# A change to a kernel

A Trainium2 kernel in Tile. Each change is traced through the code before it is run; then its result is given, and at the end why.

## The inputs

From the reference program:

~~~python
D_MODEL = 1024
BATCH = 1
SEQ = 1024
DEPTH = 1
D_MIX = D_MODEL
GROUP_WIDTH = D_MIX // 4
POOL_WINDOWS = (2, 4, 8, 16)
POOL_GROUP = GROUP_WIDTH // len(POOL_WINDOWS)
SCONV_K = 3
SSD_D_INNER = GROUP_WIDTH
SSD_HEAD_DIM = 64
SSD_HEADS = SSD_D_INNER // SSD_HEAD_DIM
SSD_GROUPS = 2
SSD_STATE = 128
SSD_CONV_K = 4
SSD_CHUNK = 128
SSD_CONV_DIM = SSD_D_INNER + 2 * SSD_GROUPS * SSD_STATE
S5_WIDTH = GROUP_WIDTH
S5_GROUP = 16
S5_GROUPS = S5_WIDTH // S5_GROUP
S5_STATE = 64
MLP_HIDDEN = 4 * D_MODEL
EPS = 1e-6
IN_SPLITS = (GROUP_WIDTH,
             GROUP_WIDTH, GROUP_WIDTH, GROUP_WIDTH,
             SSD_D_INNER, SSD_CONV_DIM, SSD_HEADS,
             S5_WIDTH)
D_IN_PROJ = sum(IN_SPLITS)
IN_SPLIT_IDX = tuple(int(v) for v in np.cumsum(IN_SPLITS)[:-1])
kernel_name = "hymba_style_pool_conv_ssd_s5_hybrid"
f32 = jnp.float32
_first_inputs = setup_inputs
_narrow_inputs = setup_inputs
~~~

## The kernel

This version passes the check below. Parts that the changes do not touch are left out, as marked.

~~~python
import math
from contextlib import ExitStack
import numpy as np
import concourse.bass as bass
import concourse.tile as tile
from concourse import mybir
from concourse._compat import with_exitstack
F32 = mybir.dt.float32
F32R = mybir.dt.float32r
BF16 = mybir.dt.bfloat16
I32 = mybir.dt.int32
AF = mybir.ActivationFunctionType
ALU = mybir.AluOpType
ADD, SUB, MUL = ALU.add, ALU.subtract, ALU.mult
D = 1024
S = 1024
NB = 8
P = 128
EPS = 1e-6
MAGIC = 12582912.0
LOG2E = 1.4426950408889634
LN2_HI = 0.693145751953125
LN2_LO = math.log(2.0) - LN2_HI
TWO_PI = 2.0 * math.pi
PI_1 = 6.28125
PI_2 = 0.001934051513671875
PI_3 = TWO_PI - PI_1 - PI_2
NEG = -1.0e30
BUFS = {"u": 16, "x": 8, "m": 4, "g5": 3, "s": 8, "t": 8}
_PK = [
    ("ident", 128), ("winv", 2), ("corr", 32),
    ("nw", 8), ("nw2", 8), ("ada_b", 48), ("bw", 8),
    ("scw", 6), ("cvw", 24), ("cvb", 6), ("psc", 2), ("glub", 2),
    ("dtb", 4), ("ssdr", 4), ("are", 8), ("aim", 8), ("lst", 8), ("alog", 4),
    ("mle", 128), ("bre", 128), ("bim", 128), ("cre", 128), ("cim", 128), ("dmat", 128),
]
_OFF = {}
_n = 0
for _k, _w in _PK:
    _OFF[_k] = (_n, _w)
    _n += _w
NPK = _n
@with_exitstack
def body(ctx: ExitStack, tc: tile.TileContext, x, c, pk, adaT, w_x, w_s5, w_z, w_pl, w_gl, w_in, w_out, w1, w2, fnw, out):
    nc = tc.nc
    V, A, PE, G, SY = nc.vector, nc.scalar, nc.tensor, nc.gpsimd, nc.sync
    const = ctx.enter_context(tc.tile_pool(name="const", bufs=1))
    sm = ctx.enter_context(tc.tile_pool(name="sm", bufs=1))
    gp = ctx.enter_context(tc.tile_pool(name="gp", bufs=1))
    wp = ctx.enter_context(tc.tile_pool(name="wp", bufs=1))
    pp = ctx.enter_context(tc.tile_pool(name="pp", bufs=4, space=bass.MemoryType.PSUM))
    dr = ctx.enter_context(tc.tile_pool(name="dr", bufs=1, space=bass.MemoryType.DRAM))
    def gran(name, dt=F32, tag="m"):
        return gp.tile([P, 1024], dt, tag=tag, name=name, bufs=BUFS[tag])
    def half(name, dt=F32, tag="s"):
        return gp.tile([P, 512], dt, tag=tag, name=name, bufs=BUFS[tag])
    def bank(name, tag="ms"):
        return pp.tile([P, 512], F32, tag=tag, name=name)
    def small(name, w):
        return sm.tile([P, w], F32, tag=name, name=name)
    def f(t):
        return t.bitcast(F32)
    H = (slice(0, 512), slice(512, 1024))
    first = _OFF["mle"][0]
    pkt = const.tile([P, first], F32, tag="pkt", name="pkt")
    pk2 = const.tile([P, NPK - first], F32, tag="pk2", name="pk2")
    def pv(name, lo=0, hi=None):
        o, w = _OFF[name]
        t, o = (pkt, o) if o < first else (pk2, o - first)
        return t[:, o + lo:o + (w if hi is None else hi)]
    c_row = gran("c_row", tag="u")
    SY.dma_start(out=c_row[0:1, :], in_=c)
    SY.dma_start(out=pkt, in_=pk[:, 0:first])
    ident = pv("ident")
    one = const.tile([P, 1], F32, tag="one", name="one")
    G.memset(one, 1.0)
    xt = [gran(f"x{tb}", tag="x") for tb in range(NB)]
    def load_x(tbs):
        for tb in tbs:
            SY.dma_start(out=xt[tb], in_=x[tb * P:(tb + 1) * P, :])
    load_x(range(4))
    def load_w(src, name):
        t = wp.tile([P, 1024], F32, tag="ws", name=f"ws_{name}", bufs=2)
        SY.dma_start(out=t, in_=src)
        return t
    def split_w(t, name):
        hi = wp.tile([P, 1024], F32R, tag="w", name=f"wh_{name}", bufs=8)
        lo = wp.tile([P, 1024], F32R, tag="w", name=f"wl_{name}", bufs=8)
        with tc.high_priority():
            A.copy(out=hi, in_=t)
            V.tensor_tensor(out=lo, in0=t, in1=f(hi), op=SUB)
        return hi, lo
    _cnt = [0]
    arena = {}
    def new_arena(name):
        arena["t"], arena["o"] = [half(f"{name}{i}") for i in range(2)], 0
        for t in arena["t"]:
            V.memset(t[:, 0:1], 0.0)
    def tmp(w):
        o = arena["o"]
        if o // 512 != (o + w - 1) // 512:
            o = 512
        arena["o"] = o + w
        return arena["t"][o // 512][:, o % 512:o % 512 + w]
    def tt(a, b, op, o=None, eng=None):
        if o is None:
            o = tmp(a.shape[1])
        (eng or V).tensor_tensor(out=o, in0=a, in1=b, op=op)
        return o
    def tsc(a, s1, op0, s2=None, op1=None, o=None):
        if o is None:
            o = tmp(a.shape[1])
        if op1 is None:
            V.tensor_scalar(out=o, in0=a, scalar1=s1, scalar2=None, op0=op0)
        else:
            V.tensor_scalar(out=o, in0=a, scalar1=s1, scalar2=s2, op0=op0, op1=op1)
        return o
    def stt(a, s, b, op0, op1, o=None):
        if o is None:
            o = tmp(a.shape[1])
        V.scalar_tensor_tensor(out=o, in0=a, scalar=s, in1=b, op0=op0, op1=op1)
        return o
    def exp_parts(z):
# ... lines 124 to 133 left out
        ki = sm.tile([P, n], I32, tag=f"ti{_cnt[0]}", name=f"ti{_cnt[0]}")
        V.tensor_scalar(out=ki, in0=kf, scalar1=127.0, scalar2=8388608.0, op0=ADD, op1=MUL)
# ... lines 136 to 138 left out
    def s5_small():
        R = prm
# ... lines 141 to 146 left out
        V.tensor_copy(out=R["aexp"], in_=ex[:, 8:12])
        are, aim = pv("are"), pv("aim")
# ... lines 149 to 178 left out
        V.reciprocal(out=rden, in_=den)
# ... lines 180 to 187 left out
        V.tensor_copy(out=Lr[:, 8:16], in_=lre)
        V.tensor_copy(out=Li[:, 8:16], in_=lim)
# ... lines 190 to 214 left out
        def unit(c_, s_):
            tt(s_, s_, MUL, o=nt)
            tt(c_, c_, MUL, o=nt2)
            tt(nt, nt2, ADD, o=nt)
            tsc(nt, -0.5, MUL, 1.5, ADD, o=nt)
            tt(c_, nt, MUL, o=c_)
            tt(s_, nt, MUL, o=s_)
# ... lines 222 to 246 left out
        def square(c_, s_, co, so):
            stt(s_, 2.0, c_, MUL, MUL, o=so)
            stt(s_, -2.0, s_, MUL, MUL, o=co)
            tsc(co, 1.0, ADD, o=co)
            unit(co, so)
# ... lines 252 to 259 left out
        ps = bank(f"cb{h}", "pj")
        PE.matmul(ps, one[0:1, :].to_broadcast([1, P]), c_row[0:1, H[h]], start=True, stop=True)
        A.activation(out=cond[:, H[h]], in_=ps, func=AF.Tanh, scale=0.5)
        V.scalar_tensor_tensor(out=cond[:, H[h]], in0=cond[:, H[h]], scalar=1.0, in1=ps, op0=ADD, op1=MUL)
    mod = small("mod", 48)
    lastload = [None]
    def ada_load(s, j, tag="m"):
        t = gran(f"ada{s}_{j}", tag=tag)
        lastload[0] = SY.dma_start(out=t, in_=adaT[s * 8 + j])
        return t
    def ada_block(s, j, t):
        col = mod[:, s * 8 + j:s * 8 + j + 1]
        V.scalar_tensor_tensor(out=t, in0=t, scalar=0.5, in1=cond, op0=MUL, op1=MUL, accum_out=col)
# ... lines 273 to 277 left out
    V.tensor_scalar(out=adab1, in0=pv("ada_b"), scalar1=1.0, scalar2=None, op0=ADD)
    def modulation(s_sh, s_sc, j, mulcol, shcol, wname):
        i, k = s_sc * 8 + j, s_sh * 8 + j
        V.scalar_tensor_tensor(out=mulcol[:, j:j + 1], in0=mod[:, i:i + 1], scalar=adab1[:, i:i + 1],
                               in1=pv(wname, j, j + 1), op0=ADD, op1=MUL)
        V.tensor_tensor(out=shcol[:, j:j + 1], in0=mod[:, k:k + 1], in1=pv("ada_b", k, k + 1), op=ADD)
    mhalf = small("mhalf", 1)
    V.memset(mhalf, -0.5)
    def rstd_of(ss, scale, eps, name):
        n = ss.shape[1]
        r = stat(name, n)
        G.tensor_scalar(out=r, in0=ss, scalar1=scale, scalar2=eps, op0=MUL, op1=ADD)
        G.tensor_tensor(out=r, in0=r, in1=mhalf.to_broadcast([P, n]), op=ALU.pow)
        return r
    def stat(nm, w=1):
        return sm.tile([P, w], F32, tag="stat", name=nm, bufs=8)
    def normalise(t, junk, nm):
        ss = stat(f"ss_{nm}")
        A.activation(out=junk, in_=t, func=AF.Square, accum_out=ss)
        return rstd_of(ss, 1.0 / D, EPS, f"rs_{nm}")
    def modulated_T(n, k, h, mulcol, shcol, hi, lo, nm, act, t=None):
        ps = bank(f"tp_{nm}{k}{h}")
        for t4 in range(4):
            PE.transpose(ps[:, t4 * P:(t4 + 1) * P], n[h * 4 + t4][:, k * P:(k + 1) * P], ident)
        m, b = mulcol[:, k:k + 1], shcol[:, k:k + 1]
        A.activation(out=hi[:, H[h]], in_=ps, func=AF.Identity, scale=m, bias=b)
        t = t or half(f"t32_{nm}{k}{h}")
        if act:
            A.activation(out=t, in_=ps, func=AF.Identity, scale=m, bias=b)
        else:
            V.tensor_scalar(out=t, in0=ps, scalar1=m, scalar2=b, op0=MUL, op1=ADD)
        return V.tensor_tensor(out=lo[:, H[h]], in0=t, in1=f(hi[:, H[h]]), op=SUB)
    kpad = [dr.tile([32, 4, 240], F32, tag=f"kpad{b}", name=f"kpad{b}") for b in range(2)]
# ... lines 311 to 313 left out
        G.dma_start(out=kpad[b][:, :, 0:112], in_=zt[0:32, 0:448].rearrange("p (q t) -> p q t", q=4))
    def s5_large(b):
# ... lines 316 to 323 left out
        V.tensor_scalar(out=ncim, in0=pq("cim"), scalar1=-1.0, scalar2=None, op0=MUL)
# ... lines 325 to 329 left out
        for o, src in ((bdr, bbr), (bdi, bbi)):
            o4 = o.rearrange("p (q g h) -> p q g h", q=4, g=2)
            for g2 in range(2):
                s_ = slice(64 * g2, 64 * g2 + 64)
                V.tensor_copy(out=o4[s_, :, g2, :], in_=r3(src)[s_])
        Lb = lambda t, lo: (t[:, lo * 8:lo * 8 + 64].rearrange("p (m q) -> p q m", m=8)[:, q0:q0 + 4, :]
                            .unsqueeze(3).to_broadcast([P, 4, 8, 16]))
        Bb = lambda a: r3(a).unsqueeze(2).to_broadcast([P, 4, 8, 16])
        g4 = lambda t: t.rearrange("p (q m h) -> p q m h", q=4, m=8)
        ga, gb_ = half(f"s5ta{b}"), half(f"s5tb{b}")
        WT = []
        for nm, p1, p2, op in (("r", Lr, Li, SUB), ("i", Li, Lr, ADD)):
            w_ = half(f"s5w{nm}{b}")
            tt(Bb(bbr), Lb(p1, 0), MUL, o=g4(ga))
            tt(Bb(bbi), Lb(p2, 0), MUL, o=g4(gb_))
            tt(ga, gb_, op, o=w_)
            ps = bank(f"wtp{nm}{b}")
            for q in range(4):
                PE.transpose(ps[:, q * P:(q + 1) * P], w_[:, q * P:(q + 1) * P], ident)
            wt = half(f"wT{nm}{b}", tag="t")
            A.copy(out=wt, in_=ps)
            WT.append(wt)
        CPr, CPi = half(f"cpr{b}", tag="t"), half(f"cpi{b}", tag="t")
        tt(Bb(pq("cre")), Lb(Lr, 1), MUL, o=g4(ga))
        tt(Bb(ncim), Lb(Li, 1), MUL, o=g4(gb_))
        tt(ga, gb_, ADD, o=CPr)
        tt(Bb(ncim), Lb(Lr, 1), MUL, o=g4(ga))
        tt(Bb(pq("cre")), Lb(Li, 1), MUL, o=g4(gb_))
        tt(ga, gb_, SUB, o=CPi)
        kal = half(f"kal{b}")
        ps = bank(f"kps{b}")
        for q in range(4):
            lr_, li_ = bdr[:, q * 32:q * 32 + 32], bdi[:, q * 32:q * 32 + 32]
            o = ps[0:32, q * P:(q + 1) * P]
            c16 = slice(q * 16, q * 16 + 16)
            PE.matmul(o[:, 0:16], lr_, pq("cre")[:, c16], start=True, stop=False)
            PE.matmul(o[:, 0:16], li_, ncim[:, c16], start=False, stop=True)
            PE.matmul(o[:, 16:128], lr_, CPr[:, q * P:q * P + 112], start=True, stop=False)
            PE.matmul(o[:, 16:128], li_, CPi[:, q * P:q * P + 112], start=False, stop=True)
        A.copy(out=kal[0:32, :], in_=ps[0:32, :])
        k3 = kal.rearrange("p (q t) -> p q t", q=4)
        V.tensor_tensor(out=k3[0:32, :, 0:16], in0=k3[0:32, :, 0:16], in1=r3(pq("dmat"))[0:32], op=ADD)
        T = []
        SY.dma_start(out=kpad[b][:, :, 112:240], in_=k3[0:32])
        kp = kpad[b]
        for g2 in range(2):
            t = half(f"toep{g2}{b}", tag="t")
            src = bass.AP(tensor=kp.tensor, offset=kp[g2 * 16:g2 * 16 + 16].offset,
                          ap=[[16, 8], [960, 16], [240, 4], [1, 128]])
            SY.dma_start(out=t.rearrange("p (q i) -> p q i", q=4), in_=src)
            T.append(t)
        ct, st = half(f"ct{b}", tag="t"), half(f"st{b}", tag="t")
        lo = [t[:, q0:q0 + 4, :].unsqueeze(2).to_broadcast([P, 4, 8, 16]) for t in prm["elo"]]
        hi = [t[:, q0:q0 + 4, :].unsqueeze(3).to_broadcast([P, 4, 8, 16]) for t in prm["ehi"]]
        tt(lo[0], hi[0], MUL, o=g4(ga))
        tt(lo[1], hi[1], MUL, o=g4(gb_))
        tt(ga, gb_, SUB, o=ct)
        tt(lo[0], hi[1], MUL, o=g4(ga))
        tt(lo[1], hi[0], MUL, o=g4(gb_))
        tt(ga, gb_, ADD, o=st)
        return WT, (CPr, CPi), T, (ct, st)
    def s5_half(b, tables, Vb, GT):
        WT, CP, T, (ct, st) = tables
        U = []
        for h in range(2):
            ps = bank(f"s5t{b}{h}")
            for g4 in range(4):
                g = h * 4 + g4
                PE.transpose(ps[:, g4 * P:(g4 + 1) * P], Vb[:, g * P:(g + 1) * P], ident)
            u_ = half(f"s5u{b}{h}")
            A.copy(out=u_, in_=ps)
            U.append(u_)
        ug = lambda g: U[g // 4][:, (g % 4) * P:(g % 4 + 1) * P]
        Zr, Zi, t1, t2 = (half(f"s5{n}{b}") for n in ("zr", "zi", "t1", "t2"))
        pr, pi = bank(f"s5sr{b}"), bank(f"s5si{b}")
        for q in range(4):
            for g2 in range(2):
                for w_, o in ((WT[0], pr), (WT[1], pi)):
                    PE.matmul(o[64 * g2:64 * g2 + 64, q * P:(q + 1) * P],
                              w_[:, q * P + 64 * g2:q * P + 64 * g2 + 64], ug(2 * q + g2), start=True, stop=True)
        tt(pr, ct, MUL, o=t1)
        tt(pi, st, MUL, o=t2)
        tt(t1, t2, ADD, o=Zr)
        tt(pi, ct, MUL, o=t1)
        tt(pr, st, MUL, o=t2)
        tt(t1, t2, SUB, o=Zi)
        for z in (Zr, Zi):
            for q in range(4):
                sl = slice(q * P, (q + 1) * P)
                V.tensor_tensor_scan(out=z[:, sl], data0=prm["mag8"][:, 4 * b + q:4 * b + q + 1].to_broadcast([P, P]),
                                     data1=z[:, sl], initial=0.0, op0=MUL, op1=ADD)
        q3 = lambda t: t.rearrange("p (q c) -> p q c", q=4)
        X = [half(f"s5xr{b}"), half(f"s5xi{b}")]
        for xx, a, c_, op in ((X[0], ct, st, SUB), (X[1], st, ct, ADD)):
            V.memset(q3(xx)[:, :, 0:1], 0.0)
            tt(Zr, a, MUL, o=t1)
            tt(Zi, c_, MUL, o=t2)
            last = V.tensor_tensor(out=q3(xx)[:, :, 1:128], in0=q3(t1)[:, :, 0:127], in1=q3(t2)[:, :, 0:127], op=op)
        Gs = gran(f"s5g{b}", tag="g5")
        c0 = math.sqrt(2.0 / math.pi)
        v8 = lambda t: t.rearrange("p (i e) -> p i e", i=8)
        for g2 in range(2):
            ps = bank(f"s5y{b}{g2}")
            s_ = slice(64 * g2, 64 * g2 + 64)
            for q in range(4):
                o = ps.rearrange("p (i g e) -> p i g e", i=8, g=4)[:, :, q, :]
                qs = slice(q * P, (q + 1) * P)
                PE.matmul(o, X[0][s_, qs], CP[0][s_, qs], start=True, stop=False)
                PE.matmul(o, X[1][s_, qs], CP[1][s_, qs], start=False, stop=False)
                PE.matmul(o, ug(2 * q + g2), T[g2][:, qs], start=False, stop=True)
            a_, b_ = half(f"s5sq{b}{g2}"), half(f"s5th{b}{g2}")
            A.activation(out=a_, in_=ps, func=AF.Square)
            V.tensor_scalar(out=a_, in0=a_, scalar1=0.044715 * c0, scalar2=c0, op0=MUL, op1=ADD)
            tt(a_, ps, MUL, o=b_)
            A.activation(out=b_, in_=b_, func=AF.Tanh)
            V.scalar_tensor_tensor(out=v8(Gs)[:, :, g2 * 64:(g2 + 1) * 64], in0=v8(b_), scalar=1.0, in1=v8(ps),
                                   op0=ADD, op1=MUL)
        gt3 = GT.rearrange("p (c i) -> p i c", i=8)
        for h in range(2):
            ps = bank(f"s5gp{b}{h}")
            for i4 in range(4):
                i = h * 4 + i4
                PE.transpose(ps[:, i4 * P:(i4 + 1) * P], Gs[:, i * P:(i + 1) * P], ident)
            A.copy(out=gt3[:, h * 4:(h + 1) * 4, :], in_=ps.rearrange("p (i c) -> p i c", i=4))
        return last
    def s5_glu(GT):
        ys = []
        hb = small("hglub", 2)
        glw = half("glw")
        SY.dma_start(out=glw, in_=w_gl)
        A.mul(out=hb, in_=pv("glub"), mul=0.5)
        for h in range(2):
            for mb in range(2):
                ps = bank(f"glu{mb}{h}")
                for k in range(2):
                    PE.matmul(ps, glw[:, k * 256 + mb * P:k * 256 + (mb + 1) * P], GT[k][:, H[h]],
                              start=(k == 0), stop=(k == 1))
                th = half(f"ydt{mb}{h}")
                A.activation(out=th, in_=ps, func=AF.Tanh, scale=0.25, bias=hb[:, mb:mb + 1])
                ys.append(th)
        for h in range(2):
            for mb in range(2):
                g = GT[mb][:, H[h]]
                V.scalar_tensor_tensor(out=g, in0=ys[2 * h + mb], scalar=1.0, in1=g, op0=ADD, op1=MUL)
        return [[t[:, H[h]] for h in range(2)] for t in GT]
    def proj_mm(ps, hi, lo, ub, lb, ks, halves, first, last):
        for w_, u_, a, b in ((hi, ub, True, False), (hi, lb, False, False), (lo, ub, False, True)):
            for h in halves:
                PE.matmul(ps[h], w_[:, ks], u_[:, H[h]], start=(a and first), stop=(b and last))
    between = [(s_, j) for s_ in (5, 3) for j in range(NB)]
    def ada_some(n):
        for s_, j in between[:n]:
            ada_block(s_, j, load_w(adaT[s_ * 8 + j], f"ada{s_}_{j}"))
        del between[:n]
    def proj(m, nm):
        hi, lo = split_w(load_w(w_in[m], nm), nm)
        ps = [bank(f"pj{nm}{h}", "pj") for h in range(2)]
        for k in range(NB):
            proj_mm(ps, hi, lo, uh[k], ul[k], slice(k * P, (k + 1) * P), (0, 1), k == 0, k == NB - 1)
        return ps
    NX = 6
    XAT = 8
    def ready(tbs):
        for tb in tbs:
            r = normalise(xt[tb], gran(f"j_u{tb}", tag="u" if tb < 4 else "g5"), f"u{tb}")
            V.tensor_scalar(out=xt[tb], in0=xt[tb], scalar1=r, scalar2=None, op0=MUL)
    xw = []
    def load_xw(k):
        t = wp.tile([P, 1024], F32, tag="ws", name=f"ws_x{k}", bufs=2)
        SY.dma_start(out=t[:, 0:768], in_=w_x[k])
        return t
    def split_xw(k, t):
        if k % 2 == 0:
            xw.append([(wp.tile([P, 1024], F32R, tag="w", name=f"w{n_}_x{k}", bufs=8), half(f"w{n_}_y{k}", F32R, "t"))
                       for n_ in "hl"])
        (h4, h2), (l4, l2) = xw[-1]
        e = k % 2
        for hi, lo, a, w in ((h4, l4, 0, 512), (h2, l2, 512, 256)):
            hi, lo, src = hi[:, e * w:(e + 1) * w], lo[:, e * w:(e + 1) * w], t[:, a:a + w]
            A.copy(out=hi, in_=src)
            V.tensor_tensor(out=lo, in0=src, in1=f(hi), op=SUB)
    def xw_of(k, i):
        (h4, h2), (l4, l2) = xw[k // 2]
        o = (k % 2) * (512 if i < 4 else 256) + (i % 4) * P
        return (h4, l4, o) if i < 4 else (h2, l2, o)
    ada_tag = ("m", "g5")
    uh = [gran(f"uh{k}", F32R, "u") for k in range(NB)] if False else []
    ul = []
    ready(range(4))
    xb = []
    for h in range(2):
        if h == 0:
            ps = [bank(f"pjx{i}{h}", "pj" if i < 4 else "ms") for i in range(NX)]
        for k in range(NB):
            if h == 0:
                t = load_xw(k)
                ab = [ada_load(e, k, ada_tag[e]) for e in (1, 0)]
                if k == XAT:
                    with tc.issue_after(lastload[0].ins):
                        load_x(range(4, NB))
                split_xw(k, t)
                for e in (1, 0):
                    ada_block(e, k, ab[1 - e])
                modulation(0, 1, k, amul, ash, "nw")
                uh.append(gran(f"uh{k}", F32R, "u"))
                ul.append(gran(f"ul{k}", F32R, "u"))
            elif k == 0:
                with tc.issue_after(lastload[0].ins):
                    if XAT >= NB:
                        load_x(range(4, NB))
                    SY.dma_start(out=pk2, in_=pk[:, first:])
                    plw = small("plw", 256)
                    SY.dma_start(out=plw, in_=w_pl)
                ready(range(4, NB))
            modulated_T(xt, k, h, amul, ash, uh[k], ul[k], "u", True)
            if h == 1 and k == 0:
                for i in range(NX):
                    xb.append(gran(f"xb{i}", tag="x" if i < 4 else "m"))
                    A.copy(out=xb[i][:, H[0]], in_=ps[i])
                ps = [bank(f"pjx{i}{h}", "pj" if i < 4 else "ms") for i in range(NX)]
            if h == 1:
                for e in (2, 4):
                    ada_block(e, k, ada_load(e, k, "g5"))
            for i in range(NX):
                wh, wl, o = xw_of(k, i)
                c_ = slice(o, o + P)
                PE.matmul(ps[i], wh[:, c_], uh[k][:, H[h]], start=(k == 0), stop=False)
                PE.matmul(ps[i], wh[:, c_], ul[k][:, H[h]], start=False, stop=False)
                PE.matmul(ps[i], wl[:, c_], uh[k][:, H[h]], start=False, stop=(k == NB - 1))
    for i in range(NX):
        A.copy(out=xb[i][:, H[1]], in_=ps[i])
    cvwh, cvbh = small("cvwh", 24), small("cvbh", 6)
    V.tensor_scalar(out=cvwh, in0=pv("cvw"), scalar1=0.5, scalar2=None, op0=MUL)
    V.tensor_scalar(out=cvbh, in0=pv("cvb"), scalar1=0.5, scalar2=None, op0=MUL)
    def conv_silu(i):
        cv, x_ = gran(f"cv{i}"), xb[i]
        o = x_ if i < 4 else gran(f"xa{i}", tag="x")
        A.activation(out=cv, in_=x_, func=AF.Identity, scale=cvwh[:, i * 4 + 3:i * 4 + 4], bias=cvbh[:, i:i + 1])
        for j in range(3):
            d_ = 3 - j
            V.scalar_tensor_tensor(out=cv[:, d_:], in0=x_[:, :S - d_], scalar=cvwh[:, i * 4 + j:i * 4 + j + 1],
                                   in1=cv[:, d_:], op0=MUL, op1=ADD)
        A.activation(out=o, in_=cv, func=AF.Tanh)
        V.scalar_tensor_tensor(out=o, in0=o, scalar=1.0, in1=cv, op0=ADD, op1=MUL)
        return o
    xact = [None] * NX
    for i in (4, 5):
        xact[i] = conv_silu(i)
    NS = 260
    s5w = [split_w(load_w(w_s5[i], f"s5{i}"), f"s5{i}") for i in range(3)]
    Vt = [gran(f"s5v{i}", tag="g5") for i in range(2)]
    dts = small("dts", 32)
    dtd = dr.tile([S, 4], F32, tag="dtd", name="dtd")
    uh8 = [t.rearrange("p (c j) -> p j c", j=8) for t in uh]
    ul8 = [t.rearrange("p (c j) -> p j c", j=8) for t in ul]
    for j in range(8):
        ps = bank(f"s5p{j}", "pj")
        o = ps[:, 0:NS]
        for k in range(NB):
            wh, wl = (t[:, (k % 3) * NS:(k % 3 + 1) * NS] for t in s5w[k // 3])
            PE.matmul(o, uh8[k][:, j], wh, start=(k == 0), stop=False)
            PE.matmul(o, uh8[k][:, j], wl, start=False, stop=False)
            PE.matmul(o, ul8[k][:, j], wh, start=False, stop=(k == NB - 1))
        m = 7 - j
        for b in range(2):
            v4 = Vt[b].rearrange("p (g m h) -> p g m h", g=8, m=8)
            A.copy(out=v4[:, :, m, :], in_=ps[:, b * P:(b + 1) * P].rearrange("p (g h) -> p g h", g=8))
        A.copy(out=dts[:, j * 4:(j + 1) * 4], in_=ps[:, 256:260])
    G.dma_start(out=dtd.rearrange("(c j) h -> c (j h)", j=8), in_=dts)
    dtr = small("dtr", 32)
    G.dma_start(out=dtr.rearrange("p (q h) -> p q h", q=8), in_=dtd.rearrange("(q l) h -> l q h", q=8))
    GT = Vt
    tables = s5_large(0)
    new_arena("dtar")
    r8 = lambda t: t.rearrange("p (q h) -> p q h", q=8)
    hb8 = lambda t: t.unsqueeze(1).to_broadcast([P, 8, 4])
    dtx = tmp(32)
    tt(r8(dtr), hb8(pv("dtb")), ADD, o=r8(dtx))
    nab = stt(dtx, -1.0, dtx, MUL, ALU.min)
    tk, pt = exp_parts(nab)
    ex = tt(tk, pt, ADD)
    sden = tsc(ex, 2.0, ADD)
    V.reciprocal(out=sden, in_=sden)
    sv = tt(ex, sden, MUL)
    s2 = tt(sv, sv, MUL)
    p_ = tsc(s2, 1.0 / 15.0, MUL)
    for q in (13.0, 11.0, 9.0, 7.0, 5.0, 3.0):
        stt(p_, 1.0 / q, s2, ADD, MUL, o=p_)
    p_ = stt(p_, 1.0, sv, ADD, MUL, o=p_)
    rl = tsc(dtx, 0.0, ALU.max)
    dt = stt(p_, 2.0, rl, MUL, ADD, small("dt", 32))
    adt = tmp(32)
    V.scalar_tensor_tensor(out=r8(adt), in0=r8(dt), scalar=-1.0, in1=hb8(prm["aexp"]), op0=MUL, op1=MUL)
    ah = sm.tile([P, 32], F32R, tag="adth", name="adth")
    al = sm.tile([P, 32], F32R, tag="adtl", name="adtl")
    V.tensor_copy(out=ah, in_=adt)
    V.tensor_tensor(out=al, in0=adt, in1=f(ah), op=SUB)
    mgr = const.tile([P, P], F32R, tag="mgr", name="mgr")
    oner = const.tile([P, 1], F32R, tag="oner", name="oner")
    mgb = const.tile([P, P], BF16, tag="mgb", name="mgb")
    ngb = const.tile([P, P], BF16, tag="ngb", name="ngb")
    A.activation(out=mgr, in_=pv("mle"), func=AF.Copy, scale=-1.0, bias=1.0)
    A.copy(out=oner, in_=one)
    onr = oner.to_broadcast([P, P])
    A.activation(out=mgb, in_=pv("mle"), func=AF.Copy, scale=-1.0, bias=1.0)
    A.activation(out=ngb, in_=ident, func=AF.Copy, scale=NEG)
    last = s5_half(0, tables, Vt[0], GT[0])
    with tc.issue_after(last.ins):
        last = s5_half(1, s5_large(1), Vt[1], GT[1])
    yd = s5_glu(GT)
    for i in range(4):
        xact[i] = conv_silu(i)
    xsT, BT, CT = xact[0:2], xact[2:4], xact[4:6]
    zw = [split_w(load_w(w_z[i], f"z{i}"), f"z{i}") for i in range(2)]
    sz = [gran(f"sz{i}", tag="x") for i in range(2)]
    for t2_ in range(4):
        ps = bank(f"zp{t2_}", "pj")
        for e in range(2):
            o = ps[:, e * 256:(e + 1) * 256]
            ts_ = slice((2 * t2_ + e) * P, (2 * t2_ + e + 1) * P)
            for k in range(NB):
                wh, wl = (t[:, (k % 4) * 256:(k % 4 + 1) * 256] for t in zw[k // 4])
                PE.matmul(o, uh[k][:, ts_], wh, start=(k == 0), stop=False)
                PE.matmul(o, uh[k][:, ts_], wl, start=False, stop=False)
                PE.matmul(o, ul[k][:, ts_], wh, start=False, stop=(k == NB - 1))
        t = sz[t2_ // 2][:, H[t2_ % 2]]
        A.activation(out=t, in_=ps, func=AF.Tanh, scale=0.5)
        V.scalar_tensor_tensor(out=t, in0=t, scalar=1.0, in1=ps, op0=ADD, op1=MUL)
    def row_of(s_, nm, row=None):
        col = small(f"{nm}c", 8)
        tt(mod[:, s_ * 8:s_ * 8 + 8], pv("ada_b", s_ * 8, s_ * 8 + 8), ADD, o=col)
        row = row or [gran(nm, tag="g5")]
        for h in range(2):
            ps = bank(f"{nm}{h}")
            for j in range(4):
                PE.matmul(ps[:, j * P:(j + 1) * P], col[:, h * 4 + j:h * 4 + j + 1].to_broadcast([P, P]), ident,
                          start=True, stop=True)
            o = 0
            for r in row:
                a, b = max(o, 512 * h), min(o + r.shape[1], 512 * h + 512)
                if a < b:
                    A.copy(out=r[:, a - o:b - o], in_=ps[:, a - 512 * h:b - 512 * h])
                o += r.shape[1]
        return row
    g1row = row_of(2, "g1row")[0]
    ps = bank("sfx")
    for o, l_ in ((ps[:, 0:32], mgr), (ps[:, 32:64], onr)):
        PE.matmul(o, l_, ah, start=True, stop=False)
        PE.matmul(o, l_, al, start=False, stop=True)
    sfx = small("sfxe", 64)
    A.activation(out=sfx, in_=ps[:, 0:64], func=AF.Exp)
    cdec = sfx[:, 32:64]
    dtdte = tt(dt, sfx[:, 0:32], MUL, small("dtdte", 32))
    yc = xsT
    carry = small("carry", 256)
    h4 = lambda t: t.rearrange("p (g h l) -> p g h l", g=2, h=2)
    h64 = lambda t: t.rearrange("p (h e) -> p h e", h=4)
    for q in range(8):
        cs = slice(q * P, (q + 1) * P)
        qh = slice(q * 4, (q + 1) * 4)
        b64 = lambda t: t[:, qh].unsqueeze(2).to_broadcast([P, 4, 64])
        mb = pv("mle").unsqueeze(1).to_broadcast([P, 4, P])
        R_ = []
        for src, nm in ((ah, "Rh"), (al, "Rl")):
            o = half(f"{nm}{q}", F32R)
            for hd in range(4):
                A.activation(out=o[:, hd * P:(hd + 1) * P], in_=pv("mle"), func=AF.Copy,
                             scale=f(src)[:, q * 4 + hd:q * 4 + hd + 1])
            R_.append(o)
        psd, pse, pss, pst = (bank(f"sd{n_}{q}") for n_ in "dest")
        PE.matmul(psd, mgr, R_[0], start=True, stop=False)
        PE.matmul(psd, mgr, R_[1], start=False, stop=False)
        PE.matmul(psd, ngb, mgb.unsqueeze(1).to_broadcast([P, 4, P]), start=False, stop=True)
        dec, E = half(f"dec{q}"), half(f"E{q}")
        A.activation(out=dec, in_=psd, func=AF.Exp)
        for g in range(2):
            PE.matmul(pss[:, g * P:(g + 1) * P], BT[g][:, cs], CT[g][:, cs], start=True, stop=True)
            PE.transpose(pst[:, g * P:(g + 1) * P], xsT[g][:, cs], ident)
            PE.transpose(pst[:, 256 + g * P:256 + (g + 1) * P], BT[g][:, cs], ident)
        tt(h4(dec), pss[:, 0:256].rearrange("p (g l) -> p g l", g=2).unsqueeze(2).to_broadcast([P, 2, 2, P]), MUL,
           o=h4(dec))
# ... lines 711 to 716 left out
        if q < 7:
            A.copy(out=btk, in_=pst[:, 256:512])
        if q > 0:
            PE.matmul(pse, onr, R_[0], start=True, stop=False)
            PE.matmul(pse, onr, R_[1], start=False, stop=True)
            A.activation(out=E, in_=pse, func=AF.Exp)
            for g in range(2):
                e2 = E[:, g * 256:(g + 1) * 256].rearrange("p (h l) -> p h l", h=2)
                tt(e2, CT[g][:, cs].unsqueeze(1).to_broadcast([P, 2, P]), MUL, o=e2)
        psy = bank(f"sy{q}")
        for hd in range(4):
            o, he = psy[:, hd * 64:(hd + 1) * 64], slice(hd * 64, (hd + 1) * 64)
            PE.matmul(o, dec[:, hd * P:(hd + 1) * P], xdt[:, he], start=True, stop=(q == 0))
            if q > 0:
                PE.matmul(o, E[:, hd * P:(hd + 1) * P], carry[:, he], start=False, stop=True)
        if q < 7:
# ... lines 733 to 735 left out
            if q == 0:
                A.copy(out=carry, in_=pss[:, 256:512])
            else:
                tt(h64(carry), b64(cdec), MUL, o=h64(carry))
                tt(carry, pss[:, 256:512], ADD, o=carry)
        tt(yv, psy[:, 0:256], ADD, o=yv)
        tt(yv, sz[q // 4][:, (q % 4) * 256:(q % 4 + 1) * 256], MUL, o=yv)
        ss = stat(f"ssc{q}")
        A.activation(out=xdt, in_=yv, func=AF.Square, accum_out=ss)
        r = rstd_of(ss, 1.0 / 256, 4.0 * EPS, f"rsc{q}")
        V.tensor_scalar(out=yv, in0=yv, scalar1=r, scalar2=None, op0=MUL)
        for g in range(2):
            PE.transpose(psy[:, 256 + g * P:256 + (g + 1) * P], yv[:, g * P:(g + 1) * P], ident)
            A.copy(out=yc[g][:, cs], in_=psy[:, 256 + g * P:256 + (g + 1) * P])
    def norm_of(grp, y, eps, tag):
        ps = bank(f"bss{grp}", "pj")
        sq = [gran(f"sq{grp}{b}", tag=tag) for b in range(2)]
        for h in range(2):
            for b in range(2):
                A.activation(out=sq[b][:, H[h]], in_=y[b][h], func=AF.Square)
            tt(sq[0][:, H[h]], sq[1][:, H[h]], ADD, o=sq[0][:, H[h]])
        for tb in range(NB):
            PE.matmul(ps[:, tb:tb + 1], sq[0][:, tb * P:(tb + 1) * P], one, start=True, stop=True)
        r = small(f"br{grp}", 8)
        V.tensor_scalar(out=r, in0=ps[:, 0:8], scalar1=1.0 / 256, scalar2=eps, op0=MUL, op1=ADD)
        G.tensor_tensor(out=r, in0=r, in1=mhalf.to_broadcast([P, 8]), op=ALU.pow)
# ... lines 762 to 764 left out
        ps = proj(b, f"pl{b}")
# ... lines 766 to 768 left out
        def slide(o, i_, n, lo, hi):
            A.copy(out=o[lo:hi, 0:n], in_=i_[lo:hi, 0:n])
            tt(i_[lo:hi, n:], i_[lo:hi, :S - n], ADD, o=o[lo:hi, n:])
# ... lines 772 to 782 left out
        V.scalar_tensor_tensor(out=w_, in0=w_, scalar=pv("winv", b, b + 1), in1=v, op0=MUL, op1=SUB)
        return w_
    def pool_mix(b, w_):
        y = [half(f"ya{b}{h}", tag="t") for h in range(2)]
        for h in range(2):
            ps = bank(f"pm{b}{h}", "pj")
            PE.matmul(ps, plw[:, b * P:(b + 1) * P], w_[:, H[h]], start=True, stop=True)
            A.activation(out=y[h], in_=ps, func=AF.Copy, scale=pv("psc", b, b + 1))
        ya.append(y)
# ... lines 792 to 796 left out
        ps = proj(6 + b, f"gh{b}")
        for h in range(2):
            tt(qv[:, H[h]], ps[h], MUL, o=qv[:, H[h]])
        A.activation(out=cv, in_=qv, func=AF.Copy, scale=pv("scw", b * 3 + 2, b * 3 + 3))
# ... lines 801 to 815 left out
    for b in range(2):
        ps = proj(2 + b, f"gb{b}")
# ... lines 818 to 820 left out
        yb.append(y)
    def prepare(grp, y, last=False):
        yh, yl = [], []
        for b in range(2):
# ... lines 825 to 864 left out
        SY.dma_start(out=t, in_=x[tb * P:(tb + 1) * P, :])
# ... lines 866 to 875 left out
    hd = [dr.tile([P, D], F32, tag=f"hd{tb}", name=f"hd{tb}") for tb in range(NB)]
    KQ = NB // 2
    RTAG = {"11": "u", "21": "u", "22": "u", "T4": "u", "T1": "x", "T2": "x", "T3": "m", "12": "m"}
    vop = {}
    vx = {}
    def operand(e, j):
        if (e, j) not in vop:
            vop[e, j] = gran(f"v{e}_{j}", F32R, RTAG[e])
        t = vop[e, j]
        return t[:, H[0]], t[:, H[1]]
    def split_half(hi, lo, t):
        A.copy(out=hi, in_=t)
        V.tensor_tensor(out=lo, in0=t, in1=f(hi), op=SUB)
# ... lines 889 to 918 left out
    def to_v(tb):
        if "t" not in junk:
            junk["t"] = gran("junk", tag="g5")
        r = normalise(ht[tb], junk["t"], f"v{tb}")
        SY.dma_start(out=hd[tb], in_=ht[tb])
        nv[tb] = gran(f"nv{tb}", tag="m") if tb < 4 else ht[tb]
        V.tensor_scalar(out=nv[tb], in0=ht[tb], scalar1=r, scalar2=None, op0=MUL)
        if tb % 4 == 3:
            v_half(tb // 4)
    NP = 16
    SE = ("11", "12", "22", "S1", "S2", "S3", "S4")
    spill = {(e, i): dr.tile([P, 1024], F32, tag=f"sp{e}_{i}", name=f"sp{e}_{i}") for e in SE for i in range(NP // 2)}
    def keep(e, n, t):
        SY.dma_start(out=spill[e, n // 2][:, H[n % 2]], in_=t)
    def squared(c, src=None):
        A.activation(out=c, in_=c if src is None else src, func=AF.Relu)
        A.activation(out=c, in_=c, func=AF.Square)
    def keep_sums(n, c):
        a11, a12, a21, a22 = c["11"], c["21"], c["12"], c["22"]
        s3, s2, s4 = (half(f"s{e}_{n}", tag="sts"[e - 2]) for e in (3, 2, 4))
        tt(a11, a21, SUB, o=s3)
        tt(a21, a22, ADD, o=a21)
        tt(a21, a11, SUB, o=s2)
        tt(a12, s2, SUB, o=s4)
        for e, t in (("11", a11), ("12", a12), ("22", a22), ("S1", a21), ("S2", s2), ("S3", s3), ("S4", s4)):
            keep(e, n, t)
    def three(ps, w_, u_, first, last, more=False):
        (wh, wl), (ub, lb) = w_, u_
        PE.matmul(ps, wh, ub, start=first, stop=False, skip_group_check=more)
        PE.matmul(ps, wh, lb, start=False, stop=False, skip_group_check=more)
        PE.matmul(ps, wl, ub, start=False, stop=last, skip_group_check=more)
# ... lines 950 to 953 left out
        def part(h):
            for m in range(2):
                ps = bank(f"m1{m}{h}", "pj")
                for k in range(NB):
                    three(ps, [cut(t, k * P) for t in w_[m]], operand(f"{k // KQ + 1}{h + 1}", k % KQ), k == 0, k == NB - 1)
                t = c[f"{m + 1}{h + 1}"] = half(f"c{m}{h}_{n}", tag="st"[h])
                squared(t, ps)
# ... lines 961 to 963 left out
    def hidden(n):
        tag = "ws" if n % 2 else "g5"
        t0, t1 = (gran(f"w1_{n}{e}", tag=tag) if tag == "g5" else
                  wp.tile([P, 1024], F32, tag=tag, name=f"w1_{n}{e}", bufs=2) for e in range(2))
# ... lines 968 to 970 left out
        def split(nm, t):
            o = wp.tile([P, 1024], F32R, tag="w", name=f"wo{nm}_{n}", bufs=8)
            o = o[:, H[0]], o[:, H[1]]
            with tc.high_priority():
                split_half(*o, t)
            return o
        def product(o, e, ps, first):
            for j in range(KQ):
                three(ps, [cut(t, j * P) for t in o], operand(e, j), first and j == 0, j == KQ - 1, not first)
# ... lines 980 to 985 left out
        A.copy(out=u1, in_=x_)
# ... lines 987 to 998 left out
        A.copy(out=u2, in_=x_)
# ... lines 1000 to 1007 left out
        A.copy(out=u3, in_=x_)
# ... lines 1009 to 1033 left out
    NI = NP // 2
    t2 = [None] * NI
    def raw(nm, src, tag="u"):
        t = gran(nm, tag=tag)
        SY.dma_start(out=t, in_=src)
        return t
    def pair_of(nm, t):
        hi, lo = (wp.tile([P, 1024], F32R, tag="w", name=f"{n_}_{nm}", bufs=8) for n_ in "hl")
        with tc.high_priority():
            split_half(hi, lo, t)
        return hi, lo
    def left(e, i):
        return pair_of(f"A{e}_{i}", raw(f"a{e}_{i}", spill[e, i]))
# ... lines 1047 to 1067 left out
    def banks(nm, tag):
        return [bank(f"{nm}{tb}", tag) for tb in range(4)]
    def out_product(ea, eb, ps, first, tail=0):
        steps = []
        def group(i, a, tb, l_, r_, f_, e_):
            three(ps[tb], [cut(t, a * 512 + tb * P) for t in l_], [t[:, H[a]] for t in r_], f_, e_, not first)
# ... lines 1074 to 1086 left out
    def run(*a):
        for _ in out_product(*a):
            pass
    def copies(nm, ps, tag):
        o = [half(f"{nm}{tb}", tag=tag) for tb in range(4)]
        for t, b_ in zip(o, ps):
            A.copy(out=t, in_=b_)
        return o
    g2h = [g2r[:, H[d]] for d in range(2)]
    s0, s1 = banks("q0_", "pj"), banks("q1_", "ms")
    run("11", "11", s0, True)
    u1 = copies("du1", s0, "t")
    run("12", "21", s1, True)
    hx = [None] * NB
    def load_h(tb, t):
        hx[tb] = t
        SY.dma_start(out=t, in_=hd[tb])
    for tb in range(4):
        load_h(tb, gran(f"h2_{tb}", tag="g5") if tb < 3 else wp.tile([P, 1024], F32, tag="ws", name="h2_3", bufs=2))
# ... lines 1106 to 1120 left out
    fw = wp.tile([P, 1024], F32, tag="ws", name="fw", bufs=2)
    SY.dma_start(out=fw, in_=fnw.broadcast_to([P, D]))
    def finish(tb, r):
        o = hx[tb]
        V.scalar_tensor_tensor(out=o, in0=o, scalar=r, in1=fw, op0=MUL, op1=MUL)
        SY.dma_start(out=out[tb * P:(tb + 1) * P, :], in_=o)
    for tb in range(4):
        t = half(f"c21_{tb}", tag="s")
        tt(s0[tb], g2h[0], MUL, o=t)
        hh = hx[4 + tb][:, H[0]]
        tt(hh, t, ADD, o=hh)
        finish(4 + tb, normalise(hx[4 + tb], gran(f"fj{tb}", tag="u"), f"f{4 + tb}"))
    ss1 = small("amul", 8)
    for tb in range(4):
        hh = hx[tb][:, H[1]]
        tt(u2[tb], g2h[1], MUL, o=u2[tb])
        tt(hh, u2[tb], ADD, o=hh)
        A.activation(out=u2[tb], in_=hx[tb][:, H[0]], func=AF.Square, accum_out=ss1[:, tb:tb + 1])
    for tb in out_product("S4", "22", s1, False, 2):
        t = half(f"c12_{tb}", tag="t")
        tt(s1[tb], g2h[1], MUL, o=t)
        hh = hx[tb][:, H[1]]
        tt(hh, t, ADD, o=hh)
        ss = stat(f"ssf{tb}")
        A.activation(out=t, in_=hh, func=AF.Square, accum_out=ss)
        G.tensor_tensor(out=ss, in0=ss, in1=ss1[:, tb:tb + 1], op=ADD)
        finish(tb, rstd_of(ss, 1.0 / D, EPS, f"rsf{tb}"))
def pack(i):
    g = {k: np.asarray(v) for k, v in i.items()}
    z = np.float32
    col = lambda a: np.ascontiguousarray(a.reshape(-1, P).T)
    t = {}
    r = np.arange(P)
    t["ident"] = np.eye(P, dtype=z)
    t["mle"] = (r[:, None] <= r[None, :]).astype(z)
    win = np.repeat(np.array([2, 4, 8, 16], z), 64)
    t["winv"] = col((1.0 / win).astype(z))
    cnt = np.minimum(np.arange(1, 17, dtype=z)[None, :], win[:, None])
    t["corr"] = (win[:, None] / cnt).astype(z).reshape(2, P, 16).transpose(1, 0, 2).reshape(P, 32)
    t["nw"], t["nw2"], t["ada_b"] = col(g["norm_mix_w"][0]), col(g["norm_mlp_w"][0]), col(g["ada_b"][0])
    t["scw"] = g["sconv_w"][0].T.reshape(2, P, 3).transpose(1, 0, 2).reshape(P, 6)
    t["cvw"] = g["ssd_conv_w"][0].T.reshape(6, P, 4).transpose(1, 0, 2).reshape(P, 24)
    t["cvb"] = col(g["ssd_conv_b"][0])
    order = np.arange(256).reshape(2, 4, 2, 16).transpose(0, 2, 1, 3).reshape(256)
    rows = np.concatenate([np.arange(768), 768 + order])
    t["bw"] = col(g["branch_norm_w"][0][rows])
    t["psc"], t["glub"] = col(g["pool_scale"][0]), col(g["s5_glu_b"][0][order])
    t["dtb"] = np.broadcast_to(g["ssd_dt_bias"][0][None, :], (P, 4))
    t["alog"] = np.broadcast_to(g["ssd_a_log"][0][None, :], (P, 4))
    t["ssdr"] = np.broadcast_to(g["ssd_d"][0][None, :], (P, 4))
    gq = lambda a: a.reshape(8, 2, 64, -1).transpose(1, 2, 0, 3).reshape(P, -1)
    t["are"], t["aim"] = gq(g["s5_a_re"][0]), gq(g["s5_a_im"][0])
    t["lst"] = gq(np.repeat(g["s5_log_step"][0][:, None], 64, 1))
    t["bre"], t["bim"] = gq(g["s5_b_re"][0]), gq(g["s5_b_im"][0])
    t["cre"], t["cim"] = gq(g["s5_c_re"][0].transpose(0, 2, 1)), gq(g["s5_c_im"][0].transpose(0, 2, 1))
    dm = np.zeros((P, 8, 16), z)
    d = g["s5_d"][0].reshape(8, 2, 16)
    for g2 in range(2):
        for e in range(16):
            dm[g2 * 16 + e, :, e] = d[:, g2, e]
    t["dmat"] = dm.reshape(P, 128)
    pw = np.zeros((P, 2, P), z)
    for b in range(2):
        for e in range(2):
            pw[e * 64:(e + 1) * 64, b, e * 64:(e + 1) * 64] = g["pool_w"][0][2 * b + e]
    wg = g["s5_glu_w"][0][order][:, order].reshape(2, P, 256).transpose(1, 0, 2).reshape(P, 512)
    wi = g["w_in"][0].reshape(8, P, -1).transpose(1, 0, 2)
    pk = np.concatenate([np.asarray(t[k], z).reshape(P, w) for k, w in _PK], axis=1)
    ada = np.ascontiguousarray(g["ada_w"][0].T).reshape(48, P, D)
    sd = np.concatenate([wi[:, :, 2052:2308], wi[:, :, 2048:2052]], axis=2)
    ws = np.zeros((3, P, 1024), z)
    for k in range(8):
        ws[k // 3, :, (k % 3) * 260:(k % 3 + 1) * 260] = sd[:, k]
    wz = wi[:, :, 1024:1280].reshape(P, 2, 1024).transpose(1, 0, 2)
    w2 = g["mlp_w2"][0].reshape(8, 2, 2, P, 2, 512).transpose(2, 4, 0, 3, 1, 5).reshape(32, P, 1024)
    blk = lambda a: np.ascontiguousarray(a.reshape(8, P, -1, P).transpose(2, 1, 0, 3)).reshape(-1, P, 1024)
    return {
        "x": g["x"].reshape(S, D), "c": g["c"].reshape(1, D), "pk": np.ascontiguousarray(pk), "ada": ada,
        "w_x": g["w_in"][0][:, 1280:2048].reshape(8, P, 768), "w_s5": ws, "w_z": wz, "w_pl": pw.reshape(P, 256), "w_gl": wg, "w_in": blk(g["w_in"][0][:, :1024]), "w_out": g["w_out"][0][rows].reshape(8, P, D),
        "w1": blk(g["mlp_w1"][0]), "w2": w2, "fnw": g["final_norm_w"].reshape(1, D),
    }
def kernel(**inputs):
    import concourse.bacc as _bacc
    import concourse.tile as _tile
    from concourse import mybir as _mybir
    from concourse.bass_utils import run_bass_kernel_spmd as _run
    nc = _bacc.Bacc("TRN2", target_bir_lowering=False, num_devices=1)
    arrays, args = {}, []
    for name, a in pack(inputs).items():
        a = np.ascontiguousarray(a)
        arrays[f"in_{name}_dram"] = a
        args.append(nc.dram_tensor(f"in_{name}_dram", a.shape, _mybir.dt.from_np(a.dtype), kind="ExternalInput").ap())
    o = nc.dram_tensor("out_0_dram", (S, D), F32, kind="ExternalOutput").ap()
    args.append(o)
    with _tile.TileContext(nc, schedule_with_timeline_sim=True) as tc:
        body(tc, *args)
    r = _run(nc, [arrays], core_ids=[0])
    return r.results[0]["out_0_dram"].reshape(1, S, D)
~~~

## The check

Each version is built for the chip and then run in the instruction-level simulator with its race detector on. The run must end, and the outputs must be finite and agree with the reference within bounds. A version can fail by a data race, a semaphore race, a deadlock, NaN or inf, wrong values, a read of memory that it has not written, or a refusal by the build. The simulator fills memory that was never written with NaN and refuses most reads of bytes that still belong to an earlier tile. Tile gives a tile its slot at its first write; tiles of one tag take their slots in the order in which the code first writes them, while other ready work may be reordered; a deadlock over slots is found when the kernel is built.

## Change 1, to the kernel above

~~~diff
--- before.py
+++ after.py
@@ -41,7 +41,7 @@
     _n += _w
 NPK = _n
 @with_exitstack
-def body(ctx: ExitStack, tc: tile.TileContext, x, c, pk, adaT, w_x, w_s5, w_z, w_pl, w_gl, w_in, w_out, w1, w2, fnw, out):
+def body(ctx: ExitStack, tc: tile.TileContext, x, c, pk, adaT, w_x, w_zd, w_pl, w_gl, w_in, w_out, w1, w2, fnw, out):
     nc = tc.nc
     V, A, PE, G, SY = nc.vector, nc.scalar, nc.tensor, nc.gpsimd, nc.sync
     const = ctx.enter_context(tc.tile_pool(name="const", bufs=1))
@@ -388,16 +388,15 @@
         tt(lo[1], hi[0], MUL, o=g4(gb_))
         tt(ga, gb_, ADD, o=st)
         return WT, (CPr, CPi), T, (ct, st)
-    def s5_half(b, tables, Vb, GT):
+    def s5_half(b, tables, GT):
         WT, CP, T, (ct, st) = tables
         U = []
         for h in range(2):
-            ps = bank(f"s5t{b}{h}")
+            u_ = half(f"s5u{b}{h}")
             for g4 in range(4):
-                g = h * 4 + g4
-                PE.transpose(ps[:, g4 * P:(g4 + 1) * P], Vb[:, g * P:(g + 1) * P], ident)
-            u_ = half(f"s5u{b}{h}")
-            A.copy(out=u_, in_=ps)
+                at = s5d[b][(4 * h + g4) * 16:(4 * h + g4 + 1) * 16].offset
+                SY.dma_start(out=u_[:, g4 * P:(g4 + 1) * P],
+                             in_=bass.AP(tensor=s5d[b].tensor, offset=at, ap=[[P, 8], [1024, 16], [1, P]]))
             U.append(u_)
         ug = lambda g: U[g // 4][:, (g % 4) * P:(g % 4 + 1) * P]
         Zr, Zi, t1, t2 = (half(f"s5{n}{b}") for n in ("zr", "zi", "t1", "t2"))
@@ -575,29 +574,30 @@
     xact = [None] * NX
     for i in (4, 5):
         xact[i] = conv_silu(i)
-    NS = 260
-    s5w = [split_w(load_w(w_s5[i], f"s5{i}"), f"s5{i}") for i in range(3)]
     Vt = [gran(f"s5v{i}", tag="g5") for i in range(2)]
-    dts = small("dts", 32)
-    dtd = dr.tile([S, 4], F32, tag="dtd", name="dtd")
-    uh8 = [t.rearrange("p (c j) -> p j c", j=8) for t in uh]
-    ul8 = [t.rearrange("p (c j) -> p j c", j=8) for t in ul]
-    for j in range(8):
-        ps = bank(f"s5p{j}", "pj")
-        o = ps[:, 0:NS]
+    s5d = [dr.tile([P, 8, P], F32, tag=f"s5d{b}", name=f"s5d{b}") for b in range(2)]
+    for b in range(2):
+        ps = proj(8 + b, f"s5{b}")
+        v8_ = Vt[b].rearrange("p (m c) -> p c m", m=8)
+        for h in range(2):
+            A.copy(out=v8_[:, h * 64:(h + 1) * 64, ::-1], in_=ps[h].rearrange("p (c j) -> p c j", j=8))
+        SY.dma_start(out=s5d[b], in_=Vt[b].rearrange("p (m c) -> p m c", m=8))
+    NZ = 260
+    zw = [split_w(load_w(w_zd[i], f"z{i}"), f"z{i}") for i in range(3)]
+    sz = [gran(f"sz{i}", tag="x") for i in range(2)]
+    dtr = small("dtr", 32)
+    for q in range(8):
+        ps = bank(f"zp{q}", "pj")
+        o, ts_ = ps[:, 0:NZ], slice(q * P, (q + 1) * P)
         for k in range(NB):
-            wh, wl = (t[:, (k % 3) * NS:(k % 3 + 1) * NS] for t in s5w[k // 3])
-            PE.matmul(o, uh8[k][:, j], wh, start=(k == 0), stop=False)
-            PE.matmul(o, uh8[k][:, j], wl, start=False, stop=False)
-            PE.matmul(o, ul8[k][:, j], wh, start=False, stop=(k == NB - 1))
-        m = 7 - j
-        for b in range(2):
-            v4 = Vt[b].rearrange("p (g m h) -> p g m h", g=8, m=8)
-            A.copy(out=v4[:, :, m, :], in_=ps[:, b * P:(b + 1) * P].rearrange("p (g h) -> p g h", g=8))
-        A.copy(out=dts[:, j * 4:(j + 1) * 4], in_=ps[:, 256:260])
-    G.dma_start(out=dtd.rearrange("(c j) h -> c (j h)", j=8), in_=dts)
-    dtr = small("dtr", 32)
-    G.dma_start(out=dtr.rearrange("p (q h) -> p q h", q=8), in_=dtd.rearrange("(q l) h -> l q h", q=8))
+            wh, wl = (t[:, (k % 3) * NZ:(k % 3 + 1) * NZ] for t in zw[k // 3])
+            PE.matmul(o, uh[k][:, ts_], wh, start=(k == 0), stop=False)
+            PE.matmul(o, uh[k][:, ts_], wl, start=False, stop=False)
+            PE.matmul(o, ul[k][:, ts_], wh, start=False, stop=(k == NB - 1))
+        t = sz[q // 4][:, (q % 4) * 256:(q % 4 + 1) * 256]
+        A.copy(out=dtr[:, q * 4:(q + 1) * 4], in_=ps[:, 256:NZ])
+        A.activation(out=t, in_=ps[:, 0:256], func=AF.Tanh, scale=0.5)
+        V.scalar_tensor_tensor(out=t, in0=t, scalar=1.0, in1=ps[:, 0:256], op0=ADD, op1=MUL)
     GT = Vt
     tables = s5_large(0)
     new_arena("dtar")
@@ -633,28 +633,13 @@
     onr = oner.to_broadcast([P, P])
     A.activation(out=mgb, in_=pv("mle"), func=AF.Copy, scale=-1.0, bias=1.0)
     A.activation(out=ngb, in_=ident, func=AF.Copy, scale=NEG)
-    last = s5_half(0, tables, Vt[0], GT[0])
+    last = s5_half(0, tables, GT[0])
     with tc.issue_after(last.ins):
-        last = s5_half(1, s5_large(1), Vt[1], GT[1])
+        last = s5_half(1, s5_large(1), GT[1])
     yd = s5_glu(GT)
     for i in range(4):
         xact[i] = conv_silu(i)
     xsT, BT, CT = xact[0:2], xact[2:4], xact[4:6]
-    zw = [split_w(load_w(w_z[i], f"z{i}"), f"z{i}") for i in range(2)]
-    sz = [gran(f"sz{i}", tag="x") for i in range(2)]
-    for t2_ in range(4):
-        ps = bank(f"zp{t2_}", "pj")
-        for e in range(2):
-            o = ps[:, e * 256:(e + 1) * 256]
-            ts_ = slice((2 * t2_ + e) * P, (2 * t2_ + e + 1) * P)
-            for k in range(NB):
-                wh, wl = (t[:, (k % 4) * 256:(k % 4 + 1) * 256] for t in zw[k // 4])
-                PE.matmul(o, uh[k][:, ts_], wh, start=(k == 0), stop=False)
-                PE.matmul(o, uh[k][:, ts_], wl, start=False, stop=False)
-                PE.matmul(o, ul[k][:, ts_], wh, start=False, stop=(k == NB - 1))
-        t = sz[t2_ // 2][:, H[t2_ % 2]]
-        A.activation(out=t, in_=ps, func=AF.Tanh, scale=0.5)
-        V.scalar_tensor_tensor(out=t, in0=t, scalar=1.0, in1=ps, op0=ADD, op1=MUL)
     def row_of(s_, nm, row=None):
         col = small(f"{nm}c", 8)
         tt(mod[:, s_ * 8:s_ * 8 + 8], pv("ada_b", s_ * 8, s_ * 8 + 8), ADD, o=col)
@@ -1187,16 +1172,16 @@
     wi = g["w_in"][0].reshape(8, P, -1).transpose(1, 0, 2)
     pk = np.concatenate([np.asarray(t[k], z).reshape(P, w) for k, w in _PK], axis=1)
     ada = np.ascontiguousarray(g["ada_w"][0].T).reshape(48, P, D)
-    sd = np.concatenate([wi[:, :, 2052:2308], wi[:, :, 2048:2052]], axis=2)
+    sd = np.concatenate([wi[:, :, 1024:1280], wi[:, :, 2048:2052]], axis=2)
     ws = np.zeros((3, P, 1024), z)
     for k in range(8):
         ws[k // 3, :, (k % 3) * 260:(k % 3 + 1) * 260] = sd[:, k]
-    wz = wi[:, :, 1024:1280].reshape(P, 2, 1024).transpose(1, 0, 2)
+    win = np.concatenate([g["w_in"][0][:, :1024], g["w_in"][0][:, 2052:2308]], axis=1)
     w2 = g["mlp_w2"][0].reshape(8, 2, 2, P, 2, 512).transpose(2, 4, 0, 3, 1, 5).reshape(32, P, 1024)
     blk = lambda a: np.ascontiguousarray(a.reshape(8, P, -1, P).transpose(2, 1, 0, 3)).reshape(-1, P, 1024)
     return {
         "x": g["x"].reshape(S, D), "c": g["c"].reshape(1, D), "pk": np.ascontiguousarray(pk), "ada": ada,
-        "w_x": g["w_in"][0][:, 1280:2048].reshape(8, P, 768), "w_s5": ws, "w_z": wz, "w_pl": pw.reshape(P, 256), "w_gl": wg, "w_in": blk(g["w_in"][0][:, :1024]), "w_out": g["w_out"][0][rows].reshape(8, P, D),
+        "w_x": g["w_in"][0][:, 1280:2048].reshape(8, P, 768), "w_zd": ws, "w_pl": pw.reshape(P, 256), "w_gl": wg, "w_in": blk(win), "w_out": g["w_out"][0][rows].reshape(8, P, D),
         "w1": blk(g["mlp_w1"][0]), "w2": w2, "fnw": g["final_norm_w"].reshape(1, D),
     }
 def kernel(**inputs):
~~~

### Trace

1. The diff, hunk by hunk.
- `body`: `w_s5` and `w_z` become one argument, `w_zd`.
- `s5_half`: drops `Vb`, the four PE transposes per half, bank `s5t`, and the ScalarE copy. `u_` (tag "s") is filled by four SY DMAs from DRAM tile `s5d[b]`.
- S5 projection: `s5w`, `dts`, `dtd`, `uh8`, `ul8` go. `proj(8 + b)` fills `Vt[b]` through a reversed write, then a store goes to `s5d[b]`. The z projection moves up here, 260 columns wide, eight "pj" banks, writing `dtr` directly.
- Calls lose `Vt[b]`; the old z block is removed.
- `pack`: `sd` holds z and dt; `win` adds 256 columns to `w_in`; the returned dict changes.

2. Arguments. The dict order is x, c, pk, ada, w_x, w_zd, w_pl, w_gl, w_in, w_out, w1, w2, fnw. `body` takes x, c, pk, adaT, w_x, w_zd, w_pl, w_gl, w_in, w_out, w1, w2, fnw. All thirteen line up, with out last.

3. Does the name `win` clobber the pooling windows? `t["winv"]` and `t["corr"]` are computed higher up, before `win = np.concatenate(...)`. Their values are already made.

4. Column ranges. The splits are 4×256 = 1024, z 1024:1280, conv 1280:2048, dt 2048:2052, S5 2052:2308. `win` is 1024 + 256 = 1280 wide, so `blk` yields 10 blocks. Block 8 is S5 channels 0..127, block 9 is 128..255. Blocks 0..7 keep their contents, so the later `proj(b)`, `proj(2 + b)` and `proj(6 + b)` read what they did. In `sd`, z is 0:256 and dt is 256:260. At k=7, `ws[2]` columns 260:520 are written; the remainder is zeros, so `split_w` over all 1024 columns reads finite data.

5. What does `proj(8 + b)` yield? `proj_mm` uses `w_[:, ks]` as lhsT and `u_[:, H[h]]` as rhs: ps[h] is [channel, token in half h]. The three products hi·uh, hi·ul, lo·uh are the old ones with operands swapped. start falls at k=0 on the first product, stop at k=7 on the last. Each `ps[h]` is a whole bank, so the two open groups share no zero region.

6. The reversed write. `v8_` views `Vt[b]`, index m·128 + c, as [p, c, m]. The slice `[:, h*64:(h+1)*64, ::-1]` has shape [128, 64, 8], step 1 over c and −128 over m, starting at m=7. The input `ps[h]` viewed (c j) has the same shape. Token 8c+j goes to m = 7−j. For h=0, c=0, j=0: element 7·128 = 896. For h=0, c=20, j=3: 4·128+20 = 532. For h=1, c=127, j=7: element 127. The halves cover c 0..63 and 64..127, all m, so all 1024 columns are written before the store. Is a negative step legal? The Trainium skill on VectorE perf modes admits step −1 for 16-bit data; it does not state a general ScalarE rule for −128. The step is a plain element step along the partition, not in dim 0. Whether the builder's slice takes `::-1` cannot be read here; nothing printed refuses it.

7. DRAM layout. `s5d[b]` is [128, 8, 128], strides 1024, 128, 1. The store's source `Vt[b]` as (m c) matches: s5d[ch, m, c]. The load for g = 4h+g4 starts at g·16·1024 with `ap=[[P, 8], [1024, 16], [1, P]]`: m, then channel-in-group, then c. Destination partition = m·16 + hh. The old path transposed `Vb[:, g*128 + m*16 + hh]` into partition m·16+hh, column c, holding token 8c+7−m: identical. Last element, g=7: 112·1024 + 7·128 + 15·1024 + 127 = 131071, the final element of the tile, so no overrun. Counts are 128·128 on both sides.

8. Source [8, 16, 128] against a destination [128, 128]: is the split outer dim accepted? The toeplitz load pairs [8, 16, 4, 128] with [128, 4, 128] the same way, and its SBUF side likewise steps partitions only in dim 0. The new one has a dimension fewer, and a contiguous last dim of 512 B. Descriptor counts are a few hundred, far below the 65,535 limit.

9. Is the load ordered behind the store? Both are issued from SY, and the Trainium skill on DMA says queue order does not order a read after a write. The order has to come from a semaphore. `s5d[b]` is a `dr.tile`, and its accesses enter Tile's history; the load names `tensor=s5d[b].tensor`, the construction used for `kpad[b]`, where a SY store of k3 precedes a SY load of the toeplitz source. The RAW edge closes it.

10. `GT = Vt`. `s5_half` overwrites `GT[b]` through `gt3`. The removed transposes were the old readers; the new reader is the store DMA, a tracked read of the same tile. Moreover `Gs` depends on `u_`, which depends on that store. Every column of `GT` is rewritten by the two copies.

11. dt. `ps[:, 256:NZ]` has tokens q·128+l on partition l; it goes to `dtr[:, q*4:(q+1)*4]`. The old round trip gave `dtr[l, q, h] = dtd[q*128+l, h]`. q=0 writes 0:4, q=3 writes 12:16, q=7 writes 28:32: all 32 columns before `r8(dtr)` is read.

12. z. Old location: `sz[t2_//2]`, half t2_%2, offset e·256, with q = 2·t2_+e. q=5: old t2_=2, e=1, giving sz[1] 256:512; new gives sz[1] (5%4)·256 = 256. q=7 gives 768:1024 both ways. ScalarE reads and a VectorE read share the bank, but Tile serialises two engines on one bank. A 260-column fp32 output is 1040 B, within 2048.

13. Slots. Tag "x" order was xb0..3, xa4, xa5, sz0, sz1 on eight slots; `conv_silu(i)` for i<4 writes in place, so moving `sz` changes no order. sz0 and sz1 need xt slots freed by the h=1 transposes, which finished feeding `uh`. Tag "w": four for the two proj calls, then six for zw; the ninth and tenth reuse proj tiles whose readers are complete matmul groups preceding them. "ws" has two and each load is consumed by its split. "g5": Vt0, Vt1, then Gs0 in the third, as earlier. "pj": banks are evacuated before reuse.

14. Could `u_` on SY cause a slot cycle? Tag "s" order is unchanged: s5u first, then Zr and so on. The DMA waits on `Vt` stores and older "s" tiles, none of which depends on `u_`. `issue_after(last.ins)` binds only instructions on VectorE, so it does not bind the half-1 loads directly; in tag "s" they follow the tiles of `s5_large(1)`, whose VectorE writes it does bind. `s5_large`, `exp_parts` and the pool parts are partly left out; they are not touched by the diff.

15. Weighing. Layouts, ranges, weights, slots and dependencies all close. The riskiest new access is the DRAM read of `s5d[b]` through a hand-built AP, closed by Tile's tracking of the `dr.tile`, as for `kpad`. The reversed slice is the leftover uncertainty, a refusal by the build being the likeliest failure. The forecast is a pass.

Verdict before the run: it passes the check (chance of passing: 84 in 100).

### Result

The version passed the check. It also gave the right result on a Trainium2 chip.

## Why change 1 passed

A near version deadlocked:

~~~text
DeadlockException: Deadlock detected!
Tile s5wr0_1466 (needed by I-1469, InstTensorTensor from kernel.py::108) is waiting for a slot of tag 's' of pool 'gp' (bufs=8); all of that tag's slots are held by s5ar0_1450, s5bd0_1451, s5ta0_1464, s5tb0_1465, s5u00_1138, s5u01_1140, s5u10_1201, s5u11_1203.
Tile ws_ada5_2_2831 (needed by I-2832, InstDMACopy from kernel.py::84) is waiting for a slot of tag 'ws' of pool 'wp' (bufs=2); all of that tag's slots are held by ws_ada5_0_2825, ws_ada5_1_2828.
[cut]
~~~

From that version to this one (the hunks that bear on the fault; one other is left out):

~~~diff
--- before.py
+++ after.py
@@ -391,5 +391,12 @@
     def s5_half(b, tables, GT):
         WT, CP, T, (ct, st) = tables
-        U = s5u[2 * b:2 * b + 2]
+        U = []
+        for h in range(2):
+            u_ = half(f"s5u{b}{h}")
+            for g4 in range(4):
+                at = s5d[b][(4 * h + g4) * 16:(4 * h + g4 + 1) * 16].offset
+                SY.dma_start(out=u_[:, g4 * P:(g4 + 1) * P],
+                             in_=bass.AP(tensor=s5d[b].tensor, offset=at, ap=[[P, 8], [1024, 16], [1, P]]))
+            U.append(u_)
         ug = lambda g: U[g // 4][:, (g % 4) * P:(g % 4 + 1) * P]
         Zr, Zi, t1, t2 = (half(f"s5{n}{b}") for n in ("zr", "zi", "t1", "t2"))
@@ -577,10 +583,4 @@
             A.copy(out=v8_[:, h * 64:(h + 1) * 64, ::-1], in_=ps[h].rearrange("p (c j) -> p c j", j=8))
         SY.dma_start(out=s5d[b], in_=Vt[b].rearrange("p (m c) -> p m c", m=8))
-        for h in range(2):
-            u_ = half(f"s5u{b}{h}")
-            at = s5d[b][h * 64:h * 64 + 16].offset
-            SY.dma_start(out=u_.rearrange("p (g c) -> p g c", g=4),
-                         in_=bass.AP(tensor=s5d[b].tensor, offset=at, ap=[[P, 8], [1024, 16], [16384, 4], [1, P]]))
-            s5u.append(u_)
     NZ = 260
     zw = [split_w(load_w(w_zd[i], f"z{i}"), f"z{i}") for i in range(3)]
~~~

The place most likely to break is tag "s", with `BUFS` giving it 8 slots. A slot returns only after its tile's last reader.

In the near version the four tiles s5u00, s5u01, s5u10 and s5u11 were first written in the projection loop, before `s5_large(0)`. Their readers are the `ug(...)` matmuls in `s5_half`. The first of these also need `WT`, and `WT` is made from `w_ = half(f"s5w{nm}{b}")`.

The message lists those four plus s5ar0, s5bd0, s5ta0 and s5tb0: 4 + 4 = 8. So s5wr0 finds no slot, while the s5u tiles wait for readers that need s5wr0. That is a cycle. The ws_ada5_2 wait is likely a consequence; the message is cut.

Both versions park the data in DRAM (`s5d`); the passing one writes `u_ = half(f"s5u{b}{h}")` only inside `s5_half`, after the tables. At s5wr0 the message's four other holders plus s5wr0 make 5 of 8. This is also where the previous kernel first wrote its s5u tiles. Slot at first write comes from the checker's terms; that the s5u tiles still hold their slots comes from the message.

The data path holds too: channel, m and c reach partition m·16+hh as before, and the tracked `s5d` tile orders load after store.

The trace in hindsight. Step 14 decided it: it asked whether `u_` could close a slot cycle and found the tag "s" order unchanged. It did not name the placement of the loads after the tables as the reason, and it gave no count of live tiles; the near version's message supplies it, 8 of 8 there. Step 15 ranked the DRAM read as the riskiest access, whereas the run that failed broke on slots. The pass settles, for build and simulator, the doubts on the `::-1` slice in step 6 and the operand shapes in step 8; the correct chip result supports both there as well. Step 14 set aside the partly left-out `s5_large`, where the creation of s5ar0 and s5bd0 is not printed.

To carry over. When a change moves a load's first write, count the tiles of its tag that stay live until its last reader, including those the tables for that reader must allocate, against `bufs`.
